# A change to a kernel

A Trainium2 kernel in raw Bass. Each change is traced through the code before it is run; then its result is given, and at the end why.

## The inputs

From the reference program:

~~~python
D_MODEL = 1024
BATCH = 1
SEQ = 256
DEPTH = 2
EXPAND = 2
D_INNER = EXPAND * D_MODEL
N_MEM = 256
EPS = 1e-6
NEG = -1e30
BIG = 1e30
POOL_WINDOWS = (2, 4, 8, 16)
POOL_WIDTH = 3 * D_INNER // 8
POOL_GROUP = POOL_WIDTH // len(POOL_WINDOWS)
RET_HEADS = 4
RET_DK = 128
RET_DV = 192
RET_CHUNK = 128
ROPE_BASE = 10000.0
MEM_HEADS = 4
MEM_DH = 128
MEM_WIDTH = MEM_HEADS * MEM_DH
NSA_HEADS = 12
NSA_KV = 2
NSA_HPG = NSA_HEADS // NSA_KV
NSA_DH = 128
CMP_BLOCK = 32
CMP_STRIDE = 16
CMP_HIDDEN = 256
SLC_BLOCK = 64
SLC_TOPK = 8
WINDOW = 512
NSA_QBLOCK = 32
REL_BUCKETS = 32
REL_MAX_DIST = 128
EVEN_SPLITS = (POOL_WIDTH, RET_HEADS * RET_DK, RET_HEADS * RET_DK, RET_HEADS * RET_DV, MEM_WIDTH, D_INNER)
ODD_SPLITS = (NSA_HEADS * NSA_DH,) + (NSA_KV * NSA_DH,) * 6 + (3 * NSA_HEADS, MEM_WIDTH, D_INNER)
EVEN_COLS = sum(EVEN_SPLITS)
ODD_COLS = sum(ODD_SPLITS)
GRID_W = 64
NA_HEADS = 8
NA_HEAD_DIM = 64
NA_WIN_ROWS = 8
NA_WIN_COLS = 16
MLA_HEADS = 8
MLA_Q_RANK = 384
def setup_inputs(seed=0):
    out = dict(first_inputs(seed))
    for name, value in second_inputs(seed + 1).items():
        if name != "x":
            out[name + "_2"] = value
    return out
def setup_inputs(seed=0):
    import zlib
    import numpy as np
    out = dict(_drawn_inputs(seed))
    spreads = {}
    factors = {'mem_norm_g': 8.0,
     'od_cmp_pe': 3.039,
     'od_cmp_b1': 8.0,
     'norm_mix_2': 7.392,
     'na_rpb_2': 6.171,
     'mla_q_norm_2': 8.0,
     'mla_kv_norm_2': 8.0,
     'norm_moe_2': 3.784,
     'norm_ple_2': 178.154,
     'norm_final_2': 181.211}
    for name, (base, spread) in spreads.items():
        noise = np.random.default_rng([zlib.crc32(name.encode()), seed]).standard_normal(out[name].shape)
        drawn = base * np.exp(spread * noise) if base else spread * noise
        out[name] = __import__('jax').numpy.asarray(drawn.astype(out[name].dtype))
    for name, factor in factors.items():
        out[name] = (out[name] * factor).astype(out[name].dtype)
    return out
~~~

## The kernel

This version passes the check below. Parts that the changes do not touch are left out, as marked.

~~~python
from contextlib import ExitStack
import numpy as np
import concourse.bass as bass
from concourse import mybir
ALU = mybir.AluOpType
ACT = mybir.ActivationFunctionType
F32 = mybir.dt.float32
AX = mybir.AxisListType.X
P = 128
T = 256
TT = T // P
D = 1024
KC = D // P
EPS = 1e-6
NEG = -1e30
RING = 12
SLOT = 2048
RH, RDK, RDV = 4, 128, 192
HALFV = RDV // 2
MH = 4
NH, NKV, HPG = 12, 2, 6
CB, CS, NCMP = 32, 16, 15
BUCKETS = 32
WIN = (2, 4, 8, 16)
PAD = 16
CPAD = 32
BIASW = 384
LAYERS = 2
NAH, NAD = 8, 64
NADR, NADC = 15, 31
GRIDW = 64
MLH, MLN, MLR, MLV = 8, 64, 32, 64
QR, KVR = 384, 256
NE, CAP = 16, 32
BATCH = 4
NBIAS = 5 * NADC + GRIDW
GC_MEM, GC_EVEN, GC_ODD, GC_POOL, GC_B1, GC_L = 0, 8, 16, 24, 32, 36
GL = 29
GROWS = GC_L + LAYERS * GL
def const_arrays():
# ... lines 41 to 43 left out
    def put(name, a):
        a = np.asarray(a, np.float32).reshape(P, -1)
        at[name] = (sum(c.shape[1] for c in cols), a.shape[1])
        cols.append(a)
# ... lines 48 to 67 left out
    put("quad", np.tile(np.eye(32), (4, 1)))
# ... lines 69 to 82 left out
class Steps:
    def __init__(self, eng, sem):
        self.eng, self.sem, self.base, self.n, self.saved = eng, sem, 0, 0, []
    def link(self, ins):
        self.n += 1
        ins.then_inc(self.sem, 1)
        self.eng.wait_ge(self.sem, self.base + self.n)
    def enter(self, i, stride):
        self.saved.append((self.base, self.n, stride))
        self.base, self.n = self.base + self.n + i * stride, 0
    def leave(self, trips):
        base, n, stride = self.saved.pop()
        assert self.n == stride, ("steps of a loop's body", self.n, stride)
        self.base, self.n = base, n + trips * stride
class Ring:
    def __init__(self):
        self.n, self.extra, self.saved = 0, 0, []
    def next(self):
        n = self.n
        self.n += 1
        return n % RING, n // RING + 1 + self.extra, n
    def enter(self, i, units):
        assert units % RING == 0
        self.saved.append((self.n, self.extra, units))
        self.extra = self.extra + i * (units // RING)
    def leave(self, trips):
        start, extra, units = self.saved.pop()
        assert self.n - start == units, ("units of a loop's body", self.n - start, units)
        self.n, self.extra = start + units * trips, extra
def attention(heads, fill, s="S", t="T", v="V"):
    fill = list(fill)
    take = lambda: [fill.pop(0)] if fill else []
    out = [(s, 0)] + take()
    for h in range(heads):
        if h + 1 < heads:
            out += [(s, h + 1)]
        out += [(t, h)] + take() + [(v, h)]
    return out + fill
def proj(name, *idx):
    return [("proj", name, i) for i in idx]
EVEN = ([("norm", 0), ("normT", 0), ("norm", 1), ("uT", 0)] + proj("e_mk", 0) + [("normT", 1)]
# ... lines 124 to 132 left out
ODD = ([("norm", 2)] + proj("o_mk", 0, 1) + [("normT", 2)] + proj("o_mv", 0) + [("uT", 2)] + proj("o_xq", 0, 1) + proj("o_mv", 1)
# ... lines 134 to 142 left out
_NA = attention(NAH, proj("ql", 0, 1) + proj("kvl", 0) + proj("kr", 0) + proj("ga", 0, 1, 2, 3))
_ML = attention(MLH, proj("gb", 1, 2, 3) + proj("ya", 0, 1, 2, 3))
LAYER = (proj("naq", 0, 1) + proj("nak", 0, 1) + proj("nav", 0, 1)
# ... lines 146 to 149 left out
PLE_W = proj("pw", 0, 1, 2, 3)
PLE_G = proj("pg", 0, 1, 2, 3)
FIRST_TASKS = [e[1:] for e in EVEN + ODD if e[0] == "proj"]
LAYER_TASKS = [e[1:] for e in LAYER + PLE_W + PLE_G if e[0] == "proj"]
PBANKS = 3
def task_at(l, name, i):
    if l is None:
        k = FIRST_TASKS.index((name, i))
        return k, k % PBANKS, k // PBANKS + 1
    k = LAYER_TASKS.index((name, i))
    b = k % PBANKS
    before = len(range(b, len(FIRST_TASKS), PBANKS))
    per = len(range(b, len(LAYER_TASKS), PBANKS))
    return k, b, before + k // PBANKS + 1 + l * per
OUT_ROWS = {0: [(1536 + 256 * i, P) for i in range(2)] + [(768 + 192 * i, HALFV) for i in range(4)]
# ... lines 165 to 167 left out
OUT_CHUNKS = {0: [16, 18, 8, 10, 12, 14, 0, 2, 4, 6], 1: [12, 14, 0, 2, 4, 6, 8, 10], 2: [0, 2, 4, 6]}
SHARE = {"pool": 4, "wq": 2, "wkv": 3, "ya": 2, "yb": 2}
SPLIT = {"e_xq", "e_gate", "e_rq", "e_rk", "e_rv", "e_za", "o_xq", "o_gate", "o_q", "o_kc", "o_vc", "o_ks", "o_vs",
         "o_kw", "o_vw", "o_gl", "naq", "nak", "nav", "ql", "kvl", "kr", "ga", "gb", "pg"}
def units_of(entry):
    if entry[0] == "proj":
        name, i = entry[1:]
        n = SHARE.get(name, 1)
        return [(name, i // n)] if i % n == 0 else []
    if entry[0] == "out":
        return [("out", entry[1], i) for i in range(len(OUT_ROWS[entry[1]]))]
    if entry[0] == "cmp":
        return [("cmp1", i) for i in range(8)]
    if entry[0] == "cmpO":
        return [("cmp2", 0)]
    return []
FIRST_UNITS = [u for e in EVEN + ODD for u in units_of(e)]
LAYER_UNITS = [u for e in LAYER + PLE_W for u in units_of(e)]
MOE_UNITS = 12
PLE_UNITS = [u for e in PLE_G for u in units_of(e)]
def slots_of(units, start=0):
    at = {}
    for u in units:
        at[u] = start
        start += 1 + (u[0] in SPLIT)
    return at, start
FIRST_AT, FIRST_SLOTS = slots_of(FIRST_UNITS)
LAYER_AT, _n = slots_of(LAYER_UNITS)
PLE_AT, PER_LAYER = slots_of(PLE_UNITS, _n + NE * MOE_UNITS)
LAYER_AT.update(PLE_AT)
SPLIT_FIRST = [u for u in FIRST_UNITS if u[0] in SPLIT]
HEADS = [("naq", 0), ("naq", 1), ("pg", 0), ("pg", 1)]
SPLIT_LAYER = [u for u in LAYER_UNITS + PLE_UNITS if u[0] in SPLIT and u not in HEADS]
AHEAD = 3
# ... lines 202 to 219 left out
_FIRST = with_splits(EVEN + ODD, FIRST_AT)
_cut = _FIRST.index(("out", 0)) + 1
EVEN_PLAN, ODD_PLAN = _FIRST[:_cut], _FIRST[_cut:]
_cmp = ODD_PLAN.index(("cmp", 0))
ODD_PLAN_V = ODD_PLAN[:_cmp - 1] + [ODD_PLAN[_cmp], ODD_PLAN[_cmp - 1]] + ODD_PLAN[_cmp + 1:]
assert ODD_PLAN[_cmp - 1][0] == "split"
LAYER_PLAN = with_splits(LAYER, LAYER_AT)
PLE_PLAN = with_splits(PLE_G, PLE_AT)
def build(nc, a, out, at):
    ctx = ExitStack()
    with ctx:
        def sem(name):
            return ctx.enter_context(nc.semaphore(name))
        start = (nc.sbuf_base + 31) // 32 * 32
        ring = ctx.enter_context(nc.sbuf_tensor("ring", [P, RING * SLOT], F32))
        WORDS = 28500
        big = ctx.enter_context(nc.sbuf_tensor("big", [P, WORDS], F32))
# ... lines 237 to 239 left out
        banks = [ctx.enter_context(nc.psum_tensor(f"bank{i}", [P, 512], F32)) for i in range(8)]
        scratch = nc.dram_tensor("bias_rows", [NH, 512], F32, kind="Internal").ap()
        bias_tiles = nc.dram_tensor("bias_tiles", [P, NH, BIASW], F32, kind="Internal").ap()
        rpb_rows = nc.dram_tensor("rpb_rows", [LAYERS, P, NAH, NBIAS], F32, kind="Internal").ap()
        top = [0]
        def take(words):
            top[0] += words
            assert top[0] <= WORDS, top[0]
            return top[0] - words
        def view(off, rows, *dims, start=0):
            n = int(np.prod(dims))
            v = big[start:start + rows, off:off + n]
            if len(dims) == 1:
                return v
            names = "abcd"[:len(dims)]
            return v.rearrange(f"p ({' '.join(names)}) -> p {' '.join(names)}",
                               **{c: d for c, d in zip(names, dims)})
        def strided(off, rows, *dims):
            return bass.AP(big, off, [[WORDS, rows]] + [list(d) for d in dims])
# ... lines 259 to 262 left out
        uT = view(take(KC * T), P, KC, T)
        take(KC * T)
        uT_r, uTh_r = (big_r[:, v_at:v_at + KC * T].rearrange("p (k t) -> p k t", k=KC)
                       for v_at in (uT_at, uT_at + KC * T))
        ncon = sum(n for _, n in at.values())
        con_at = take(ncon)
        def con(name):
            o, n = at[name]
            return big[:, con_at + o:con_at + o + n]
# ... lines 272 to 284 left out
        G = view(G_at, P, 20, T)
# ... lines 286 to 318 left out
        S_W = 528
# ... lines 320 to 337 left out
        B = view(B_at, P, NAH, TT, T)
        KT, QT = view(B_at, MLN + MLR, MLH, T), view(B_at + 2048, MLN + MLR, MLH, T)
        F_at = take(NAH * NBIAS)
        Fb = view(F_at, P, NAH, NBIAS)
        Q = view(F_at, P, TT, MLH, MLN + MLR)
# ... lines 343 to 376 left out
        heads_low = sem("heads_low")
        uTh_ready = sem("uT_high")
        units_in = [sem(f"unit_in{s}") for s in range(RING)]
        begun = sem("weights_begun")
        rows_clear, setup_psum, setup_sb = sem("rows_clear"), sem("setup_psum"), sem("setup_sb")
        norm_ss, norm_rstd, u_ready = sem("norm_ss"), sem("norm_rstd"), sem("u_ready")
        uT_psum, uT_ready = sem("uT_psum"), sem("uT_ready")
        proj_done = sem("proj_done")
        evict = [sem(f"evicted{b}") for b in range(PBANKS)]
        tanh_ready = sem("tanh_ready")
        sc_done, negmax, exp_done, recip_done = sem("scores_done"), sem("negmax"), sem("exp_done"), sem("recip_done")
        probs_ready, pT_psum, pT_ready, pv_done, pv_read = (
            sem(n) for n in ("probs_ready", "pT_psum", "pT_ready", "pv_done", "pv_read"))
# ... lines 390 to 413 left out
        def done(eng, ins, s, n):
            ins.then_inc(s, 1)
            eng.wait_ge(s, n)
        waited = sem("waited")
        def stand(eng):
            eng.sem_inc(waited, 1)
        N1, N2 = len(FIRST_TASKS), len(LAYER_TASKS)
        def done_count(l, k):
            return k + 1 if l is None else N1 + k + 1 + l * N2
        def wait_done(eng, l, name, i):
            eng.wait_ge(proj_done, done_count(l, task_at(l, name, i)[0]))
        def wait_evicted(eng, l, name, i):
            _, b, n = task_at(l, name, i)
            eng.wait_ge(evict[b], n)
        def bank_of(l, name, i):
            return banks[task_at(l, name, i)[1]]
        def inc_evicted(ins, l, name, i):
            return ins.then_inc(evict[task_at(l, name, i)[1]], 1)
        def slot_at(l, unit, second=False):
            if l is None:
                n = FIRST_AT[unit] + second
                return n % RING, n // RING + 1, n - RING + 2 if n >= RING else None
            n = FIRST_SLOTS + LAYER_AT[unit] + second
            return n % RING, n // RING + 1 + l * (PER_LAYER // RING), n - RING + 2 + l * PER_LAYER
        def split_at(l, unit):
            return SPLIT_FIRST.index(unit) if l is None else \
                len(SPLIT_FIRST) + SPLIT_LAYER.index(unit) + l * len(SPLIT_LAYER)
        def words_of(name, i):
            if name == "e_gate" and i < 8:
                return KC * 2 * HALFV
            return KC * {"e_za": 2 * HALFV, "o_gl": 3 * NH, "ql": 192, "kr": MLR}.get(name, 256)
        def slot_words(s, n, words=ring):
            return words[:, s * SLOT:s * SLOT + n]
        def split_norm(l, j):
            return j - 1 if l is None else 2 + j // 2 + 2 * l
        def att_at(l, h):
            return h if l is None else 2 * MH + h + l * (NAH + MLH)
        def norm_at(l, j):
            return j if l is None else 4 + j + 3 * l
        def normT_at(l, j):
            return j if l is None else 3 + j + 3 * l
        def out_at(l, j):
            return j if l is None else 2 + l
        def wait_norm_src(eng, l, j):
            if l is None:
                eng.wait_ge(*[(mem_in, 16), (x_in, 16), (x_ready, 4), (x_ready, 8)][j])
                if j:
                    eng.wait_ge(uT_psum, 4 * min(j, 3))
            elif j == 0:
                eng.wait_ge(x_ple, TT + 4 * l)
            elif j == 1:
                eng.wait_ge(x_ready, 4 * (3 + l))
            else:
                eng.wait_ge(x_acc, 4 * (l + 1))
            if l is not None:
                eng.wait_ge(gl_ready, l + 1 if l is not LAYERS else LAYERS)
        G_OF = {"e_gate": lambda i: (HALFV, 2 * i) if i < 8 else (P, 16 + 2 * (i - 8)),
                "o_gate": lambda i: (P, 2 * i)}
        GATES = [t for t in FIRST_TASKS if t[0] in G_OF]
# ... lines 473 to 483 left out
            def slot_view(s, rows, *dims):
                v = ring[0:rows, s * SLOT:s * SLOT + int(np.prod(dims))]
                return v.rearrange("p (a b) -> p a b", a=dims[0]) if len(dims) == 2 else \
                    v.rearrange("p (a b c) -> p a b c", a=dims[0], b=dims[1])
            def load(src, rows, *dims, split=False):
                s, rnd, n = w.next()
                if n >= RING:
                    sp.wait_ge(begun, n - RING + 2 + (rnd - n // RING - 1) * RING)
                sp.dma_start(slot_view(s, rows, *dims), src).then_inc(units_in[s], 16)
                if split:
                    w.next()
            def tall(m, c0, n):
                load(m[:, c0:c0 + n].rearrange("(k p) c -> p k c", p=P), P, KC, n, split=name in SPLIT)
            def wide(m, r0, rows):
                load(m[r0:r0 + 2 * rows, :].rearrange("(k p) c -> p k c", p=rows), rows, 2, D)
# ... lines 499 to 527 left out
            def flat(m, *lead):
                return m.rearrange("l e d f -> (l e d) f") if len(m.shape) == 4 else m.rearrange("l d f -> (l d) f")
            def rows_of(m, l, n, r0, rows, c0, cols):
                return flat(m)[bass.ds(l * n + r0, rows), c0:c0 + cols]
            def tall_l(m, l, n, c0, cols, r0=0, rows=None, split=False):
                rows = rows or n
                load(rows_of(m, l, n, r0, rows, c0, cols).rearrange("(k p) c -> p k c", p=P), P, rows // P, cols,
                     split=split)
            def deep(m, row, per):
                s, rnd, n = w.next()
                last = w.next()[2] if per == 4 else n
                sp.wait_ge(begun, last - RING + 2 + (rnd - n // RING - 1) * RING)
                src = flat(m)[bass.ds(row, per * P), :].rearrange("(p r) c -> p (r c)", r=per)
                sp.dma_start(ring[:, s * SLOT:s * SLOT + per * D], src).then_inc(units_in[s], 16)
# ... lines 542 to 581 left out
        def _(pe):
# ... lines 583 to 601 left out
                def at(s, rows, *dims):
                    v = ring[0:rows, s.slot * SLOT:s.slot * SLOT + int(np.prod(dims))]
                    return v.rearrange("p (a b) -> p a b", a=dims[0])
                def parts(s, n):
                    return [slot_words(x_, KC * n, ring_r).rearrange("p (a b) -> p a b", a=KC) for x_ in (s.slot, s.high)]
                def mark(s, ins):
                    if s.first:
                        if s.step:
                            ins.then_inc(begun, s.step)
                        s.first = False
                    return ins
            unit = [None]
            def tr(dst, src):
                rows = src.shape[0]
                return nc.tensor.transpose(dst, src, ident[0:rows, 0:rows])
            def norm_T(l, j):
                pe.wait_ge(u_ready, 2 * (normT_at(l, j) + 1))
                for b in range(4):
                    for k in range(2 * b, 2 * b + 2):
                        for t in range(TT):
                            ins = tr(banks[4 + b][:, (k % 2) * T + t * P:(k % 2) * T + (t + 1) * P],
                                     u[:, t, k * P:(k + 1) * P])
                    ins.then_inc(uT_psum, 1)
            def wait_uT(l, j):
                pe.wait_ge(uT_ready, 6 * (normT_at(l, j) + 1))
            def product(dst, terms, start, stop):
                for n, (lhsT, rhs) in enumerate(terms):
                    ins = unit[0].mark(mm(dst, lhsT, rhs, start=start and n == 0, stop=stop and n == len(terms) - 1))
                return ins
            def feat(bank, n, src, k_n, chunks=2, wv=None):
                width = n // chunks
                for c in range(chunks):
                    cols = slice(c * width, (c + 1) * width)
                    for k in range(k_n):
                        if src is uT:
                            lo, hi = unit[0].parts(n)
                            wh, wl, xh, xl = hi[:, k, cols], lo[:, k, cols], uTh_r[:, k, :], uT_r[:, k, :]
                            terms = [(wh, xh), (wh, xl), (wl, xh)]
                        else:
                            terms = [((unit[0].at(P, k_n, n) if wv is None else wv)[:, k, cols], src[:, k, :])]
                        ins = product(bank[0:width, c * T:(c + 1) * T], terms, k == 0, k == k_n - 1)
                return ins
            def tok(bank, n, src, k_n):
                for t in range(TT):
                    toks = slice(t * P, (t + 1) * P)
                    for k in range(k_n):
                        if src is uT:
                            lo, hi = unit[0].parts(n)
                            wh, wl, xh, xl = hi[:, k, :], lo[:, k, :], uTh_r[:, k, toks], uT_r[:, k, toks]
                            terms = [(xh, wh), (xl, wh), (xh, wl)]
                        else:
                            terms = [(src[:, k, toks], unit[0].at(P, k_n, n)[:, k, :])]
                        ins = product(bank[:, t * T:t * T + n], terms, k == 0, k == k_n - 1)
                return ins
            def project(l, name, i):
                k, b, n = task_at(l, name, i)
                if i % SHARE.get(name, 1) == 0:
                    unit[0] = Unit(l, (name, i) if name in SPLIT else None)
                    if l is not None and (name, i) == ("naq", 0):
                        unit[0].step = 2
                if not isinstance(n, int) or n > 1:
                    pe.wait_ge(evict[b], n - 1)
                if name in ("o_mk", "o_mv", "pw"):
# ... lines 665 to 668 left out
                elif name in ("e_mv", "o_mv"):
                    ins = tok(bank, 256, memT, KC)
                elif name == "e_za" or (name == "e_gate" and i < 8):
                    ins = feat(bank, 2 * HALFV, uT, KC)
                elif name in ("e_rq", "e_rk", "e_rv", "o_vs", "o_vw", "nav", "kvl"):
# ... lines 674 to 745 left out
            def probs_T(h, i, src):
                pe.wait_ge(probs_ready, i + 1)
                if not isinstance(i, int) or i >= 2:
                    pe.wait_ge(pT_ready, i - 1)
                for kt in range(TT):
                    for t in range(TT):
                        ins = tr(banks[5 + h % 2][:, kt * T + t * P:kt * T + (t + 1) * P],
                                 src[:, h % 2, t, kt * P:(kt + 1) * P])
                ins.then_inc(pT_psum, 1)
# ... lines 755 to 802 left out
            def out_proj(l, j):
# ... lines 804 to 819 left out
                for i, (_, rows) in enumerate(OUT_ROWS[j]):
# ... lines 821 to 824 left out
                    U = Unit()
# ... lines 826 to 830 left out
                    for kk in range(2):
                        for t in range(TT):
                            for half in range(2):
                                ins = U.mark(mm(banks[2 * t + half][:, :],
                                                G[0:rows, OUT_CHUNKS[j][i] + kk, t * P:(t + 1) * P],
                                                wv[:, kk, half * 512:(half + 1) * 512],
                                                start=i == 0 and kk == 0, stop=i == n - 1 and kk == 1))
                                if i == n - 1 and kk == 1:
                                    ins.then_inc(wout_done, 1)
            pe.wait_ge(consts_in, 16)
# ... lines 841 to 843 left out
            for j, plan in enumerate((EVEN, ODD)):
                kind = "eo"[j]
                P_, _ = (e_P, e_pT) if j == 0 else (o_P, o_pT)
                for entry in plan:
                    what, h = entry[0], entry[1]
                    if what == "proj":
                        project(None, *entry[1:])
                    elif what == "normT":
                        norm_T(None, h)
                    elif what == "uT":
                        wait_uT(None, h)
                    elif what == "bias":
                        pe.wait_ge(table_in, 32)
                        pe.wait_ge(setup_sb, 2)
                        mm(banks[3][0:NH, :], table, hot, start=True, stop=True).then_inc(setup_psum, 1)
                    elif what == "S":
# ... lines 860 to 911 left out
                    elif what == "cmp":
# ... lines 913 to 915 left out
                        for kv in range(2):
                            pe.wait_ge(c_x, kv + 1)
                            for part in range(4):
                                U = Unit()
# ... lines 920 to 933 left out
                    elif what == "cmpO":
                        U = Unit()
# ... lines 936 to 969 left out
            with pe.Fori(0, LAYERS) as l:
# ... lines 971 to 1018 left out
                        ins.then_inc(ple_pT, 1)
                    elif what == "out":
                        out_proj(l, 2)
                for entry in PLE_W[:2]:
                    project(l, *entry[1:])
                norm_T(l, 1)
                wait_uT(l, 1)
                pe.wait_ge(side_in, 64 * (l + 1))
                for t in range(TT):
                    for k in range(KC):
                        ins = mm(banks[4][:, t * NE:(t + 1) * NE], uT[:, k, t * P:(t + 1) * P], rw[:, k, :],
                                 start=k == 0, stop=k == KC - 1)
                ins.then_inc(rt_psum, 1)
# ... lines 1032 to 1048 left out
                with pe.Fori(0, NE // BATCH) as b:
# ... lines 1050 to 1059 left out
                    for q in range(BATCH):
                        m = l * NE + b * BATCH + q
                        for up in range(2):
                            for part in range(2):
                                if q == 0 and up == 0:
                                    pe.wait_ge(xg_ready, 2 * g4 + part + 1)
                                U = Unit(double=True)
# ... lines 1067 to 1084 left out
                        for j in range(4):
                            U = Unit()
# ... lines 1087 to 1106 left out
        def _(act):
            A = nc.scalar.activation
            act.dma_start(big[:, con_at:con_at + ncon], a["consts"]).then_inc(consts_in, 16)
            act.wait_ge(rows_clear, 2)
            def rows(name, r0, n, off, w=P):
                src = bass.AP(a[name].tensor, off, [[w, n], [1, w]])
                act.dma_start(grow[r0:r0 + n, 0:w], src).then_inc(rows_in, 16)
# ... lines 1114 to 1126 left out
            def norm_in(l, j, src):
                wait_norm_src(act, l, j)
                A(u[:, 0, :], src[:, 0, :], ACT.Square, accum_out=ss[:, 0:1]).then_inc(norm_ss, 1)
                act.wait_ge(norm_rstd, norm_at(l, j) + 1)
                A(u[:, 0, :], src[:, 0, :], ACT.Copy, scale=rstd[:, 0:1]).then_inc(u_ready, 1)
            def split(l, name, i):
                unit = (name, i)
                s0, rnd, _ = slot_at(l, unit)
                s1, _, free = slot_at(l, unit, True)
                act.wait_ge(units_in[s0], 16 * rnd)
                if free is not None:
                    act.wait_ge(begun, free)
                n = words_of(name, i)
                A(slot_words(s1, n, ring_r), slot_words(s0, n), ACT.Copy).then_inc(units_in[s1], 16)
            def norm_high(l, j, gains):
                for b in (2, 3):
                    act.wait_ge(uT_psum, 4 * normT_at(l, j) + b + 1)
                    for k in (2 * b, 2 * b + 1):
                        A(uTh_r[:, k, :], banks[4 + b][:, (k % 2) * T:(k % 2 + 1) * T], ACT.Copy,
                          scale=gains[:, k:k + 1]).then_inc(uTh_ready, 1)
            def norm_out(l, j, dst, gains):
                for b in (2, 3):
                    act.wait_ge(uT_psum, 4 * normT_at(l, j) + b + 1)
                    for k in (2 * b, 2 * b + 1):
                        A(dst[:, k, :], banks[4 + b][:, (k % 2) * T:(k % 2 + 1) * T], ACT.Copy,
                          scale=gains[:, k:k + 1]).then_inc(uT_ready, 1)
            def copy(dst, src, s):
                return A(dst, src, ACT.Copy).then_inc(s, 1)
            COPY = {
# ... lines 1156 to 1171 left out
            TANH = {"o_gl": lambda i, b: (gts, b[:, :, 0:3 * NH]),
# ... lines 1173 to 1213 left out
            def exps(h, i, buf, scale, from_bank):
                act.wait_ge(negmax, i + 1)
                if not isinstance(i, int) or i >= 2:
                    act.wait_ge(pT_psum, i - 1)
                for t in range(TT):
                    src = banks[3 + h % 2][:, t * T:(t + 1) * T] if from_bank else buf[:, h % 2, t, :]
                    A(buf[:, h % 2, t, :], src, ACT.Exp, bias=nbias[:, h % 2, t:t + 1], scale=scale,
                      accum_out=esum[:, h % 2, t:t + 1]).then_inc(exp_done, 1)
            def copy_pT(h, i, dst):
                act.wait_ge(pT_psum, i + 1)
                if not isinstance(i, int) or i >= 2:
                    act.wait_ge(pv_done, i - 1)
                copy(dst[:, h % 2].rearrange("p t c -> p (t c)"), banks[5 + h % 2][:, :], pT_ready)
            NORM = {0: (memx, memT, gT[:, GC_MEM:]), 1: (x, uT, gT[:, GC_EVEN:]), 2: (x, uT, gT[:, GC_ODD:])}
# ... lines 1228 to 1366 left out
        def _(dve):
            V = nc.vector
            steps = Steps(dve, v_step)
            def norm_stats(l, j, src):
                wait_norm_src(dve, l, j)
                V.tensor_tensor_reduce(out=u[:, 1, :], in0=src[:, 1, :], in1=src[:, 1, :], scale=1.0, scalar=0.0,
                                       op0=ALU.mult, op1=ALU.add, accum_out=ss[:, 1:2]).then_inc(norm_ss, 1)
                dve.wait_ge(norm_rstd, norm_at(l, j) + 1)
            def norm_rows(l, j, src):
                norm_stats(l, j, src)
                V.tensor_scalar(u[:, 1, :], src[:, 1, :], rstd[:, 1:2], None, ALU.mult).then_inc(u_ready, 1)
            def norm_cols(l, j, dst, gains):
                for b in (0, 1):
                    dve.wait_ge(uT_psum, 4 * normT_at(l, j) + b + 1)
                    V.tensor_tensor(dst[:, 2 * b:2 * b + 2, :], banks[4 + b][:, :].rearrange("p (k c) -> p k c", k=2),
                                    gains[:, 2 * b:2 * b + 2].unsqueeze(2).broadcast_to([P, 2, T]),
                                    ALU.mult).then_inc(uT_ready, 1)
                dve.wait_ge(uT_ready, 6 * (normT_at(l, j) + 1))
            def norm(l, j, src, dst, gains):
                norm_rows(l, j, src)
                norm_cols(l, j, dst, gains)
            def norm_parts(l, j, gains):
                base = 4 * normT_at(l, j)
                for b in (0, 1):
                    dve.wait_ge(uT_psum, base + b + 1)
                    steps.link(V.tensor_tensor(uTh_r[:, 2 * b:2 * b + 2, :],
                                               banks[4 + b][:, :].rearrange("p (k c) -> p k c", k=2),
                                               gains[:, 2 * b:2 * b + 2].unsqueeze(2).broadcast_to([P, 2, T]), ALU.mult))
                for k in range(KC):
                    if k in (4, 6):
                        dve.wait_ge(uTh_ready, 4 * split_norm(l, j) + k - 2)
                    ins = V.scalar_tensor_tensor(
                        out=uT_r[:, k, :], in0=banks[4 + k // 2][:, (k % 2) * T:(k % 2 + 1) * T],
                        scalar=gains[:, k:k + 1], in1=uTh_r[:, k, :].bitcast(F32), op0=ALU.mult, op1=ALU.subtract)
                    if k >= 2:
                        ins.then_inc(uT_ready, 1)
                dve.wait_ge(uT_ready, 6 * (normT_at(l, j) + 1))
            def split(l, name, i):
                s0, _, _ = slot_at(l, (name, i))
                s1, rnd, _ = slot_at(l, (name, i), True)
                dve.wait_ge(units_in[s1], 16 * rnd)
                n = words_of(name, i)
                V.tensor_tensor(slot_words(s0, n, ring_r), slot_words(s0, n), slot_words(s1, n, ring_r).bitcast(F32),
                                ALU.subtract).then_inc(lo_ready, 1)
            def norm_last(l, j, g, signal):
                norm_stats(l, j, x)
                for t in range(TT):
                    V.scalar_tensor_tensor(out=x[:, t, :], in0=x[:, t, :], scalar=rstd[:, t:t + 1], in1=g,
                                           op0=ALU.mult, op1=ALU.mult).then_inc(signal, 1)
                dve.wait_ge(signal, TT)
            def rope_half(o1, o2, x1, x2, cos, sin, signal):
                t4 = [view(rp_at + 128 * n, P, *x1.shape[1:]) if int(np.prod(x1.shape[1:])) == 128 else
                      view(rp_at + 128 * n, P, int(np.prod(x1.shape[1:]))).rearrange(
                          "p (a b c) -> p a b c", a=x1.shape[1], b=x1.shape[2]) for n in range(4)]
                for dst, p, q in zip(t4, (x1, x2, x1, x2), (cos, sin, sin, cos)):
                    steps.link(V.tensor_tensor(dst, p, q, ALU.mult))
                steps.link(V.tensor_tensor(o1, t4[0], t4[1], ALU.subtract))
                V.tensor_tensor(o2, t4[2], t4[3], ALU.add).then_inc(signal, 1)
            def evacuate(l, name, i):
                evacuate_task(l, name, i)
                if name in G_OF or name in ("e_rq", "e_rk", "pool", "ya"):
                    wait_evicted(dve, l, name, i)
# ... lines 1429 to 1494 left out
            def smax(h, i, scale):
                dve.wait_ge(sc_done, i + 1)
                b = banks[3 + h % 2][:, :].rearrange("p (t c) -> p t c", t=TT)
                steps.link(V.tensor_reduce(nmax[:, h % 2, :], b, AX, ALU.max, negate=True))
                done(dve, V.tensor_scalar(nbias[:, h % 2, :], nmax[:, h % 2, :], scale, None, ALU.mult), negmax, i + 1)
            def recip(h, i):
                dve.wait_ge(exp_done, 2 * (i + 1))
                done(dve, V.reciprocal(rsum[:, h % 2, :], esum[:, h % 2, :]), recip_done, i + 1)
            def add_out(l, j):
                for c in range(4):
                    dve.wait_ge(wout_done, 4 * out_at(l, j) + c + 1)
                    xs = x[:, c // 2, (c % 2) * 512:(c % 2 + 1) * 512]
                    done(dve, V.scalar_tensor_tensor(out=xs, in0=banks[c][:, :], scalar=0.5, in1=xs, op0=ALU.mult,
                                                     op1=ALU.add), x_ready, 4 * out_at(l, j) + c + 1)
            NORM = {0: (memx, memT, gT[:, GC_MEM:]), 1: (x, uT, gT[:, GC_EVEN:]), 2: (x, uT, gT[:, GC_ODD:])}
# ... lines 1510 to 1634 left out
            with dve.Fori(0, LAYERS) as l:
# ... lines 1636 to 1639 left out
                for entry in LAYER_PLAN:
# ... lines 1641 to 1687 left out
                    elif what == "LN":
# ... lines 1689 to 1697 left out
                        V.tensor_copy(KT[MLN:MLN + MLR], banks[6][0:MLR, T:2 * T].unsqueeze(1)
                                      .broadcast_to([MLR, MLH, T])).then_inc(ln_ready, 1)
                        dve.wait_ge(ln_ready, 4 * (l + 1))
                    elif what == "pT":
# ... lines 1702 to 1712 left out
                steps.link(V.reciprocal(rt[:, 4:6], rt[:, 2:4]))
                V.tensor_tensor(aff, aff, rt[:, 4:6].unsqueeze(2).broadcast_to([P, TT, NE]), ALU.mult).then_inc(aff_ready, 1)
                dve.wait_ge(aff_ready, l + 1)
                steps.link(V.tensor_scalar(affh, aff, 0.5, None, ALU.mult))
# ... lines 1717 to 1731 left out
                with dve.Fori(0, NE // BATCH) as b:
                    g4 = l * (NE // BATCH) + b
                    steps.enter(b, BATCH)
                    V.tensor_tensor(onehot, con("iota").unsqueeze(1).unsqueeze(1).broadcast_to([P, TT, BATCH, CAP]),
                                    idxT[:, :, bass.ds(b * BATCH, BATCH)].unsqueeze(3)
                                    .broadcast_to([P, TT, BATCH, CAP]), ALU.is_equal).then_inc(onehot_ready, 1)
                    for n in range(2):
                        dve.wait_ge(gathered, 2 * g4 + n + 1)
# ... lines 1740 to 1773 left out
        def _(pool):
# ... lines 1775 to 1778 left out
            g.memset(view(z_at, HALFV, 4, PAD + T)[:, :, 0:PAD], 0.0).then_inc(rows_clear, 1)
            pool.wait_ge(consts_in, 16)
            neghalf = con("neghalf")
            def norm(l, j):
                pool.wait_ge(norm_ss, 2 * (norm_at(l, j) + 1))
                if l is not None:
                    stand(pool)
                steps.link(g.tensor_scalar(ms, ss, 1.0 / D, EPS, ALU.mult, ALU.add))
                g.tensor_tensor(rstd, ms, neghalf[:, 0:2], ALU.pow).then_inc(norm_rstd, 1)
            def split(l, name, i):
                s0, _, _ = slot_at(l, (name, i))
                s1, rnd, _ = slot_at(l, (name, i), True)
                pool.wait_ge(units_in[s1], 16 * rnd)
                n = words_of(name, i)
                g.tensor_tensor(slot_words(s0, n, ring_r), slot_words(s0, n), slot_words(s1, n, ring_r).bitcast(F32),
                                ALU.subtract).then_inc(heads_low, 1)
            def normalise(h, i, buf):
                pool.wait_ge(recip_done, i + 1)
                g.tensor_tensor(buf[:, h % 2], buf[:, h % 2], rsum[:, h % 2, :].unsqueeze(2).broadcast_to([P, TT, T]),
                                ALU.mult).then_inc(probs_ready, 1)
            for j, plan in enumerate((EVEN, ODD)):
                for entry in plan:
# ... lines 1801 to 1805 left out
                    elif what == "RO":
                        pool.wait_ge(r_var, h + 1)
                        steps.link(g.tensor_scalar(gnr[:, h % 2, :], gn2[:, h % 2, :, 1], EPS, None, ALU.add))
                        g.tensor_tensor(gnr[:, h % 2, :], gnr[:, h % 2, :], neghalf[:, 0:2], ALU.pow).then_inc(r_rstd, 1)
                    elif entry[1:2] == ("e_za",):
                        i = entry[2]
                        wait_evicted(pool, None, "e_za", i)
                        if i == 0:
                            steps.link(g.memset(zb[1][:, :, 0:PAD], 0.0))
                        s_, w_ = zb[0], 1
                        for n in range(i + 1):
# ... lines 1817 to 1819 left out
                            s_, w_ = d_, 2 * w_
                        first = con("invc")[0:HALFV, i * PAD:(i + 1) * PAD].unsqueeze(1).broadcast_to([HALFV, 2, PAD])
                        o = pooled[:, 2 * i:2 * i + 2, :]
                        steps.link(g.tensor_scalar(o[:, :, PAD:], s_[:, :, 2 * PAD:], 1.0 / WIN[i], None, ALU.mult))
                        steps.link(g.tensor_tensor(o[:, :, 0:PAD], s_[:, :, PAD:2 * PAD], first, ALU.mult))
                        g.tensor_tensor(o, o, zb[0][:, :, PAD:], ALU.subtract).then_inc(pooled_ready, 1)
                    elif what == "NT":
                        pool.wait_ge(n_fac, h + 1)
                        base = sx_at + (h % 2) * 2 * S_W
                        fac = nfac[:, h % 2]
                        for t in range(TT):
                            s_ = strided(base + t * S_W, P, (T, 2), (1, P * (t + 1)))
                            g.tensor_tensor(s_, s_, fac[:, t, 1:3].unsqueeze(2).broadcast_to([P, 2, P * (t + 1)]), ALU.mult)
                        s_ = strided(base + 2 * T, P, (S_W, 2), (1, NCMP))
                        g.tensor_tensor(s_, s_, fac[:, :, 0].unsqueeze(2).broadcast_to([P, 2, NCMP]),
                                        ALU.mult).then_inc(n_probs, 1)
            norm(None, 3)
            with pool.Fori(0, LAYERS) as l:
                steps.enter(l, POOL_LAYER)
                norm(l, 0)
                for unit in HEADS[:2]:
                    split(l, *unit)
                pool.wait_ge(side_in, 64 * (l + 1))
                for h in range(NAH):
                    g.tensor_tensor(
                        strided(B_at + h * TT * T, P, (T, TT), (GRIDW, 4), (1, GRIDW)),
                        strided(F_at + h * NBIAS + 2 * NADC, P, (-2 * NADC, TT), (NADC, 4), (1, GRIDW)),
                        con("namask").unsqueeze(1).unsqueeze(1).broadcast_to([P, TT, 4, GRIDW]),
                        ALU.add).then_inc(nabias, 1)
                for entry in LAYER:
# ... lines 1850 to 1852 left out
                    elif what == "latent":
                        pool.wait_ge(lat_ss, l + 1)
                        for n, wd in enumerate((QR, KVR)):
                            stand(pool)
                            steps.link(g.tensor_scalar(lms[:, 2 * n:2 * n + 2], lss[:, 2 * n:2 * n + 2], 1.0 / wd, EPS,
                                                       ALU.mult, ALU.add))
                        g.tensor_tensor(lrstd, lms, neghalf[:, 0:4], ALU.pow).then_inc(lat_rstd, 1)
                norm(l, 1)
                pool.wait_ge(idx_ready, l + 1)
                stand(pool)
                with pool.Fori(0, NE // BATCH) as b:
                    for q in range(BATCH):
                        m = l * NE + b * BATCH + q
                        if q == 0:
                            pool.wait_ge(onehot_ready, l * (NE // BATCH) + b + 1)
                        else:
                            pool.wait_ge(comb_psum, m)
                        g.tensor_tensor(prep, onehot[:, :, q, :].unsqueeze(2).broadcast_to([P, TT, 4, CAP]),
                                        affh[:, :, bass.ds(b * BATCH + q, 1)].unsqueeze(3)
                                        .broadcast_to([P, TT, 4, CAP]), ALU.mult).then_inc(slots_ready, 1)
                norm(l, 2)
                for unit in HEADS[2:]:
                    split(l, *unit)
                steps.leave(LAYERS)
            norm(LAYERS, 0)
STEPS_LAYER, POOL_LAYER = 71, 5
_INS = ["x", "mem", "norm_g", "final_g", "mem_norm_g", "rel_bias", "ev_w_in", "ev_pool_w", "ev_pool_scale",
        "ev_w_mem_kv", "ev_w_out", "od_w_in", "od_cmp_pe", "od_cmp_w1", "od_cmp_b1", "od_cmp_w2", "od_w_mem_kv",
        "od_w_out", "p_2", "norm_mix_2", "w_in_2", "na_rpb_2", "mla_q_norm_2", "mla_wq_up_2", "mla_kv_norm_2",
        "mla_wkv_up_2", "w_na_o_2", "w_mla_o_2", "w_out_2", "norm_moe_2", "w_router_2", "moe_w1_2", "moe_w3_2",
        "moe_w2_2", "norm_ple_2", "ple_gate_w_2", "ple_w_2", "norm_final_2"]
def kernel(**inputs):
# ... lines 1885 to 1889 left out
    for name, arr in [(n, inputs[n]) for n in _INS] + [("consts", consts), ("decay", decay), ("hot", hot)]:
        arr = np.ascontiguousarray(arr)
        arrays[f"in_{name}"] = arr
        args[name] = nc.dram_tensor(f"in_{name}", arr.shape, mybir.dt.from_np(arr.dtype), kind="ExternalInput").ap()
    out = nc.dram_tensor("out", (1, T, D), F32, kind="ExternalOutput").ap()
# ... lines 1895 to 1897 left out
~~~

## The check

Each version is built for the chip and then run in the instruction-level simulator with its race detector on. The run must end, and the outputs must be finite and agree with the reference within bounds. A version can fail by a data race, a semaphore race, a deadlock, NaN or inf, wrong values, a read of memory that it has not written, or a refusal by the build. The simulator fills memory that was never written with NaN and refuses most reads of bytes that still belong to an earlier tile.

## Change 1, to the kernel above

~~~diff
--- before.py
+++ after.py
@@ -380,7 +380,7 @@
         begun = sem("weights_begun")
         rows_clear, setup_psum, setup_sb = sem("rows_clear"), sem("setup_psum"), sem("setup_sb")
         norm_ss, norm_rstd, u_ready = sem("norm_ss"), sem("norm_rstd"), sem("u_ready")
-        uT_psum, uT_ready = sem("uT_psum"), sem("uT_ready")
+        uT_psum, uT_ready, uTl_ready = sem("uT_psum"), sem("uT_ready"), sem("uT_low")
         proj_done = sem("proj_done")
         evict = [sem(f"evicted{b}") for b in range(PBANKS)]
         tanh_ready = sem("tanh_ready")
@@ -446,6 +446,8 @@
             return words[:, s * SLOT:s * SLOT + n]
         def split_norm(l, j):
             return j - 1 if l is None else 2 + j // 2 + 2 * l
+        def whole_norm(l):
+            return 0 if l is None else 1 + l
         def att_at(l, h):
             return h if l is None else 2 * MH + h + l * (NAH + MLH)
         def norm_at(l, j):
@@ -622,8 +624,13 @@
                             ins = tr(banks[4 + b][:, (k % 2) * T + t * P:(k % 2) * T + (t + 1) * P],
                                      u[:, t, k * P:(k + 1) * P])
                     ins.then_inc(uT_psum, 1)
+            coming = [None]
             def wait_uT(l, j):
-                pe.wait_ge(uT_ready, 6 * (normT_at(l, j) + 1))
+                coming[0] = KC * split_norm(l, j)
+            def arrived(k):
+                pe.wait_ge(uTl_ready, coming[0] + k + 1)
+                if k == KC - 1:
+                    coming[0] = None
             def product(dst, terms, start, stop):
                 for n, (lhsT, rhs) in enumerate(terms):
                     ins = unit[0].mark(mm(dst, lhsT, rhs, start=start and n == 0, stop=stop and n == len(terms) - 1))
@@ -636,6 +643,8 @@
                         if src is uT:
                             lo, hi = unit[0].parts(n)
                             wh, wl, xh, xl = hi[:, k, cols], lo[:, k, cols], uTh_r[:, k, :], uT_r[:, k, :]
+                            if coming[0] is not None:
+                                arrived(k)
                             terms = [(wh, xh), (wh, xl), (wl, xh)]
                         else:
                             terms = [((unit[0].at(P, k_n, n) if wv is None else wv)[:, k, cols], src[:, k, :])]
@@ -648,6 +657,8 @@
                         if src is uT:
                             lo, hi = unit[0].parts(n)
                             wh, wl, xh, xl = hi[:, k, :], lo[:, k, :], uTh_r[:, k, toks], uT_r[:, k, toks]
+                            if coming[0] is not None:
+                                arrived(k)
                             terms = [(xh, wh), (xl, wh), (xh, wl)]
                         else:
                             terms = [(src[:, k, toks], unit[0].at(P, k_n, n)[:, k, :])]
@@ -850,6 +861,8 @@
                         project(None, *entry[1:])
                     elif what == "normT":
                         norm_T(None, h)
+                    elif what == "uT" and h == 0:
+                        pe.wait_ge(uT_ready, 6)
                     elif what == "uT":
                         wait_uT(None, h)
                     elif what == "bias":
@@ -1022,7 +1035,7 @@
                 for entry in PLE_W[:2]:
                     project(l, *entry[1:])
                 norm_T(l, 1)
-                wait_uT(l, 1)
+                pe.wait_ge(uT_ready, 6 * (whole_norm(l) + 1))
                 pe.wait_ge(side_in, 64 * (l + 1))
                 for t in range(TT):
                     for k in range(KC):
@@ -1139,7 +1152,7 @@
                 n = words_of(name, i)
                 A(slot_words(s1, n, ring_r), slot_words(s0, n), ACT.Copy).then_inc(units_in[s1], 16)
             def norm_high(l, j, gains):
-                for b in (2, 3):
+                for b in (1, 2, 3):
                     act.wait_ge(uT_psum, 4 * normT_at(l, j) + b + 1)
                     for k in (2 * b, 2 * b + 1):
                         A(uTh_r[:, k, :], banks[4 + b][:, (k % 2) * T:(k % 2 + 1) * T], ACT.Copy,
@@ -1381,26 +1394,22 @@
                     V.tensor_tensor(dst[:, 2 * b:2 * b + 2, :], banks[4 + b][:, :].rearrange("p (k c) -> p k c", k=2),
                                     gains[:, 2 * b:2 * b + 2].unsqueeze(2).broadcast_to([P, 2, T]),
                                     ALU.mult).then_inc(uT_ready, 1)
-                dve.wait_ge(uT_ready, 6 * (normT_at(l, j) + 1))
+                dve.wait_ge(uT_ready, 6 * (whole_norm(l) + 1))
             def norm(l, j, src, dst, gains):
                 norm_rows(l, j, src)
                 norm_cols(l, j, dst, gains)
             def norm_parts(l, j, gains):
-                base = 4 * normT_at(l, j)
-                for b in (0, 1):
-                    dve.wait_ge(uT_psum, base + b + 1)
-                    steps.link(V.tensor_tensor(uTh_r[:, 2 * b:2 * b + 2, :],
-                                               banks[4 + b][:, :].rearrange("p (k c) -> p k c", k=2),
-                                               gains[:, 2 * b:2 * b + 2].unsqueeze(2).broadcast_to([P, 2, T]), ALU.mult))
+                dve.wait_ge(uT_psum, 4 * normT_at(l, j) + 1)
+                steps.link(V.tensor_tensor(uTh_r[:, 0:2, :], banks[4][:, :].rearrange("p (k c) -> p k c", k=2),
+                                           gains[:, 0:2].unsqueeze(2).broadcast_to([P, 2, T]), ALU.mult))
                 for k in range(KC):
-                    if k in (4, 6):
-                        dve.wait_ge(uTh_ready, 4 * split_norm(l, j) + k - 2)
-                    ins = V.scalar_tensor_tensor(
+                    if k in (2, 4, 6):
+                        dve.wait_ge(uTh_ready, 6 * split_norm(l, j) + k)
+                    V.scalar_tensor_tensor(
                         out=uT_r[:, k, :], in0=banks[4 + k // 2][:, (k % 2) * T:(k % 2 + 1) * T],
-                        scalar=gains[:, k:k + 1], in1=uTh_r[:, k, :].bitcast(F32), op0=ALU.mult, op1=ALU.subtract)
-                    if k >= 2:
-                        ins.then_inc(uT_ready, 1)
-                dve.wait_ge(uT_ready, 6 * (normT_at(l, j) + 1))
+                        scalar=gains[:, k:k + 1], in1=uTh_r[:, k, :].bitcast(F32), op0=ALU.mult,
+                        op1=ALU.subtract).then_inc(uTl_ready, 1)
+                dve.wait_ge(uTl_ready, KC * (split_norm(l, j) + 1))
             def split(l, name, i):
                 s0, _, _ = slot_at(l, (name, i))
                 s1, rnd, _ = slot_at(l, (name, i), True)
@@ -1837,6 +1846,7 @@
             with pool.Fori(0, LAYERS) as l:
                 steps.enter(l, POOL_LAYER)
                 norm(l, 0)
+                pool.wait_ge(u_ready, 2 * (normT_at(l, 0) + 1))
                 for unit in HEADS[:2]:
                     split(l, *unit)
                 pool.wait_ge(side_in, 64 * (l + 1))
@@ -1871,11 +1881,12 @@
                                         affh[:, :, bass.ds(b * BATCH + q, 1)].unsqueeze(3)
                                         .broadcast_to([P, TT, 4, CAP]), ALU.mult).then_inc(slots_ready, 1)
                 norm(l, 2)
+                pool.wait_ge(u_ready, 2 * (normT_at(l, 2) + 1))
                 for unit in HEADS[2:]:
                     split(l, *unit)
                 steps.leave(LAYERS)
             norm(LAYERS, 0)
-STEPS_LAYER, POOL_LAYER = 71, 5
+STEPS_LAYER, POOL_LAYER = 69, 5
 _INS = ["x", "mem", "norm_g", "final_g", "mem_norm_g", "rel_bias", "ev_w_in", "ev_pool_w", "ev_pool_scale",
         "ev_w_mem_kv", "ev_w_out", "od_w_in", "od_cmp_pe", "od_cmp_w1", "od_cmp_b1", "od_cmp_w2", "od_w_mem_kv",
         "od_w_out", "p_2", "norm_mix_2", "w_in_2", "na_rpb_2", "mla_q_norm_2", "mla_wq_up_2", "mla_kv_norm_2",
~~~

### Trace

1. The hunks, in order.
- A new semaphore `uTl_ready` ("uT_low").
- A helper `whole_norm(l)`: 0 before the layers, 1 + l inside.
- PE: `wait_uT` only stores `coming[0] = KC * split_norm(l, j)`; `arrived(k)` waits on `uTl_ready`.
- `feat` and `tok` call `arrived(k)` before the terms of chunk k.
- PE: the memory norm's `uT` entry waits `uT_ready` at 6; the router's wait becomes `6 * (whole_norm(l) + 1)`.
- ACT: `norm_high` also covers bank 5 (chunks 2 and 3).
- DVE: `norm_cols` gets a new wait value; `norm_parts` keeps one wide high product, waits on `uTh_ready` at k = 2, 4, 6, and increments `uTl_ready` for each chunk.
- Pool: two new waits on `u_ready` before the splits of HEADS.
- `STEPS_LAYER` goes from 71 to 69.

2. Counts of `uTl_ready`. Each split norm gives 8 increments, all from DVE. `split_norm` gives 0 and 1 for the first part, then 2 + 2l for j = 0 and 3 + 2l for j = 2. The bases are 0, 8, then 16 and 24 for l = 0, and 32 and 40 for l = 1. PE waits base + 1 to base + 8, and DVE's closing wait is `KC * (split_norm + 1)`, or base + 8. The values follow each other without a gap.

3. Counts of `uTh_ready`. `norm_high` runs b = 1, 2, 3 with two increments each, so 6 per norm. DVE waits `6 * split_norm + k`. For norm 0 that is 2 (chunks 2, 3), 4 (chunks 4, 5) and 6 (chunks 6, 7). For index 5 it is 32, 34, 36. Each wait covers the pair about to be read, and all increments come from ACT.

4. Counts of `uT_ready`. Only `norm_cols` (2) and `norm_out` (4) still increment it, in the memory norm and in (l, 1). The totals are 6, 12, 18. PE waits 6 for `h == 0`, then 6 * (1 + l + 1), or 12 and 18. DVE waits the same in `norm_cols`. Could increments of the next whole norm fill an earlier wait? They need a later `uT_psum`, which PE issues after its own wait for the earlier total, so the thresholds cannot be met by strangers. Dispatch inside the plans that chooses `norm` or `norm_parts` is left out; the `whole_norm` and `split_norm` indices agree with j = 0 and 1 as the whole norms.

5. Who orders what PE reads? For k = 0 and 1, `uTh_r[:, 0:2, :]` is written by DVE under `steps.link`, and `uT_r` chunk 0 is written after that; `uTl_ready` base + 1 covers both. For k = 2, ACT writes the high part, DVE waits for it, then writes the low part and increments. PE's wait at base + 3 therefore covers ACT's write through DVE. At k = 7 the wait is base + 8. In `feat`, the eight waits fall in c = 0 and in `tok` in t = 0; the second pass finds `coming[0]` None, with everything already landed.

6. Does the deferral let PE touch banks 4 to 7 too early? Transposes fill banks 4 to 7; projections go to banks 0 to 2. Between the mark and the first uT projection, a score (`banks[3 + h % 2]`) or probability transpose could hit bank 4 or 5 still under DVE. In ODD, `uT` 2 is followed by `o_xq`, whose name is in SPLIT, and LAYER opens with `naq`. The rest of EVEN, and the call sites in the layer loop, are left out. If PLE_W's `pw` projections came between, they would write banks 0 to 2 and leave the mark standing. After the first split projection, DVE has read all four banks, and ACT's reads precede it.

7. PSUM banks during the norm. DVE now reads bank 4 alone, while ACT begins on bank 5 after `uT_psum` base + 2. DVE reaches bank 5 only after `uTh_ready` +2, when ACT has left it. Banks 6 and 7 follow the same pattern with +4 and +6. PE writes bank 6 while ACT reads bank 5, which are different banks. The Trainium skill's PSUM page counts read against read on one bank and quadrant as a collision, but no such pair overlaps here. DVE has no direct wait on `uT_psum` for bank 5; ACT's wait for base + 2 precedes the `uTh_ready` increment that DVE takes, so the order holds.

8. Old data under the new writers. ACT writes `uTh_r` chunks 2 and 3 after the new transposes' `uT_psum`. PE issued them after the previous products, and the tensor engine page of the Trainium skill says matmuls complete in program order. The last reads are therefore over. DVE's chunks 2 to 7 of `uT_r` inherit that through ACT, and chunks 0 and 1 through their own wait. The (l, 1) norm's uT values, ACT's half included, are read by the router before the next transposes. The gains columns 2 and 3 belong to the same buffer that ACT already reads at 4 to 7, `gT` before the layers and `gl` inside; the writers are in left-out lines.

9. Accumulator banks 0 to 2. PE's first product no longer waits for all of the norm. Chunk 0 of `uTl_ready` comes after DVE's `add_out` in program order with its `done` waits, and `project` keeps its eviction wait. ACT work before `norm_in` is covered by `u_ready`, taken in `norm_T`. Nothing older loses its order.

10. Pool's new waits. For l = 0, j = 0, the value is 2 * (3 + 1) = 8: three earlier norms give 6, then ACT's `norm_in` and DVE's `norm_rows` give 8. For j = 2 at l = 1, `normT_at` is 8, so 18 after nine such norms. Could it be a cycle? Both increments need only `norm_rstd`, which Pool issued just before, and the scale instructions follow at once in `norm_in` and `norm_rows`. Neither needs `heads_low`. Later increments need Pool's next `norm_rstd`, so this wait is met only by its own norm.

11. Steps. `norm_parts` had two links and now has one. Two split norms per layer give 71 - 2 = 69. The first part sits outside the loop and `Steps` counts it itself. Pool's 5 links are untouched since a bare wait is no link.

12. Operands. ACT reading PSUM and writing `uTh_r` in `ring_r` style is the form already used for chunks 4 to 7; the wide DVE product reads one PSUM tensor with an SBUF gain, and the low product likewise has one PSUM input. Only one semaphore is added; the full number of semaphores cannot be formed from the printed lines.

13. Forecast. No printed count or order fails. The riskiest new access is PE's read of `uTh_r` chunk 2, written by ACT while PE is already accumulating; `dve.wait_ge(uTh_ready, 6 * split_norm(l, j) + k)` before the `uTl_ready` increment closes it. What remains is a left-out wait on `uT_ready` or a plan entry between the mark and its projection. A pass is expected.

Verdict before the run: it passes the check (chance of passing: 87 in 100).

### Result

The version passed the check. It also gave the right result on a Trainium2 chip.

## Why change 1 passed

A near version failed with a data race:

~~~text
PsumBankConflict: PSUM bank conflict (core 0): DVE READ(bank4) and the earlier PE WRITE(bank4) both use PSUM bank 4, partitions 0-31, and nothing orders them: the earlier instruction is PE instruction #4165 and engine DVE is only synchronized with PE instructions through #4149.
Prior Instruction I-5708 :  PE Matmult out=[dt.float32@bank4_set:[[512, 128], [1, 16]]] in=[dt.float32@big_set+28172:[[28500, 128], [1, 16]], dt.float32@big_set+4864:[[28500, 128], [1, 128]]] start_tensor_calc=False stop_tensor_calc=False tile_size=(128, 128) tile_position=(0, 0) 
[cut]
~~~

From that version to this one:

~~~diff
--- before.py
+++ after.py
@@ -1036,5 +1036,5 @@
                     project(l, *entry[1:])
                 norm_T(l, 1)
-                wait_uT(l, 1)
+                pe.wait_ge(uT_ready, 6 * (whole_norm(l) + 1))
                 pe.wait_ge(side_in, 64 * (l + 1))
                 for t in range(TT):
~~~

The change could most easily have broken at the router. `wait_uT` no longer waits: it only stores `coming[0]`, and the wait is made later by `arrived(k)` inside `feat` or `tok`. The router calls neither. It issues `mm(banks[4][:, t * NE:(t + 1) * NE], uT[:, k, t * P:(t + 1) * P], rw[:, k, :], ...)` directly.

Bank 4 still holds the transposes that `norm_cols` reads through `banks[4 + b]`. The line `pe.wait_ge(uT_ready, 6 * (whole_norm(l) + 1))` holds PE back until two DVE and four ACT increments have landed: totals 12 and 18 for l = 0 and 1. Only the whole norms still increment `uT_ready`, so no other increments can meet the wait.

The near version has `wait_uT(l, 1)` there. Its message shows the PE write: a Matmult to bank 4 with a 16-column output (`NE`) that nothing orders with a DVE read. DVE is synchronized only through PE #4149, while the write is #4165. The reader is likely the `tensor_tensor` in `norm_cols`, which waits only on `uT_psum`.

The rule in the message is that two engines' accesses to one PSUM bank within one partition quadrant (here partitions 0-31) need an order. The Trainium skill's PSUM page agrees for one bank and quadrant on the chip. The same matmuls could also read `uT` before it is written. The near version on a chip: not run.

The trace in hindsight. The forecast was right. Step 4 decided it by recounting the router's waits as 12 and 18, and step 8 had the router read `uT` before the next transposes. The gap is that no step said the router bypasses `arrived`; step 6 asked about bank 4 only for scores and probability transposes, and step 13 ranked another access as the riskiest. Steps 4, 6, 8, 12 and 13 lean on left-out lines: plan dispatch, the rest of EVEN, the writer of the gains, the semaphore total, and a possible leftover wait. The pass settles these for the checker, and the chip run gave the right result.

To carry over. When a wait helper is changed to record a threshold that product loops honour later, check each of its callers for a consumer that bypasses those loops, and see that such a consumer keeps a direct wait before it reads the operand or writes a PSUM bank still being read.
